# Placement of the late expert down-projection weights in the weight units, and the order of the prefetch for the second layer

A Trainium2 kernel in raw Bass, reviewed for correctness before it was run.

## The reference

~~~python
import math
import jax, jax.numpy as jnp
from jax import lax
import numpy as np
D_MODEL = 1024
BATCH = 1
SEQ = 256
DEPTH = 2
A_HEAD_DIM = 64
A_HEADS = D_MODEL // A_HEAD_DIM
DILATED_PAIRS = ((128, 1), (512, 4), (2048, 16))
DBLK = 128
MLA_HEADS = D_MODEL // 64
Q_RANK = 3 * D_MODEL // 8
KV_RANK = D_MODEL // 4
NOPE_DIM = 64
ROPE_DIM = 32
QK_DIM = NOPE_DIM + ROPE_DIM
V_DIM = 64
QBLK = 128
ROPE_THETA = 10000.0
N_EXPERTS = 64
N_GROUPS = 8
TOPK_GROUPS = 4
TOP_K = 6
EXPERT_DIM = D_MODEL // 4
SHARED_DIM = D_MODEL // 4
ROUTED_SCALE = 2.5
EXPERT_BLOCK = 256
NORM_EPS = 1e-6
kernel_name = 'yoco_dilated_mla_moe_adaln_block'
def _layer_split():
    n_a = (DEPTH + 1) // 2
    return n_a, DEPTH - n_a
def rms_norm(x, g):
    x32 = x.astype(jnp.float32)
    y = x32 * lax.rsqrt(jnp.mean(x32 * x32, axis=-1, keepdims=True) + NORM_EPS)
    return (y * g.astype(jnp.float32)).astype(x.dtype)
def apply_rope(t, pos):
    half = t.shape[-1] // 2
    inv = jnp.power(ROPE_THETA, -jnp.arange(half, dtype=jnp.float32) / half)
    ang = pos.astype(jnp.float32)[..., None] * inv
    cos = jnp.cos(ang)[:, :, None, :]
    sin = jnp.sin(ang)[:, :, None, :]
    t1 = t[..., :half].astype(jnp.float32)
    t2 = t[..., half:].astype(jnp.float32)
    return jnp.concatenate([t1 * cos - t2 * sin, t1 * sin + t2 * cos], axis=-1).astype(t.dtype)
def alibi_slopes(n_heads):
    return jnp.exp2(-8.0 * jnp.arange(1, n_heads + 1, dtype=jnp.float32) / n_heads)
def dilated_branch(q, k, v, pos, slopes, dil, span):
    B, S, H, Dh = q.shape
    L = S // dil
    nb = -(-L // DBLK)
    Lp = nb * DBLK
    def residues(t):
        return jnp.swapaxes(t.reshape((B, L, dil) + t.shape[2:]), 1, 2)
    def pad_len(t, front, back):
        widths = [(0, 0)] * t.ndim
        widths[2] = (front, back)
        return jnp.pad(t, widths)
    def key_windows(t):
        t = pad_len(t, DBLK, Lp - L).reshape((B, dil, nb + 1, DBLK) + t.shape[3:])
        return jnp.concatenate([t[:, :, :-1], t[:, :, 1:]], axis=3)
    qb = pad_len(residues(q), 0, Lp - L).reshape(B, dil, nb, DBLK, H, Dh)
    kw = key_windows(residues(k))
    vw = key_windows(residues(v))
    pr = residues(pos)
    pq = pad_len(pr, 0, Lp - L).reshape(B, dil, nb, DBLK)
    pk = key_windows(pr)
    s = jnp.einsum('brnqhd,brnkhd->brnhqk', qb, kw,
                   preferred_element_type=jnp.float32) * (Dh ** -0.5)
    rel = (pq[..., :, None] - pk[..., None, :]).astype(jnp.float32)
    s = s - slopes[:, None, None] * rel[:, :, :, None]
    a_idx = jnp.arange(DBLK)[:, None]
    c_idx = jnp.arange(2 * DBLK)[None, :]
    dist = a_idx - c_idx + DBLK
    key_idx = jnp.arange(nb)[:, None, None] * DBLK + c_idx[None] - DBLK
    valid = (dist >= 0) & (dist <= span) & (key_idx >= 0)
    s = jnp.where(valid[:, None], s, -jnp.inf)
    m = jnp.max(s, axis=-1, keepdims=True)
    p = jnp.exp(s - m)
    l = jnp.sum(p, axis=-1)
    o = jnp.einsum('brnhqk,brnkhd->brnqhd', p.astype(v.dtype), vw,
                   preferred_element_type=jnp.float32)
    o = o / jnp.moveaxis(l, 3, 4)[..., None]
    lse = jnp.moveaxis(m[..., 0] + jnp.log(l), 3, 4)
    def back(t):
        rest = t.shape[4:]
        t = t.reshape((B, dil, Lp) + rest)[:, :, :L]
        return jnp.swapaxes(t, 1, 2).reshape((B, S) + rest)
    return back(o), back(lse)
def dilated_attention(h, pos, w_qkv, q_norm, k_norm, w_o):
    B, S, _ = h.shape
    qkv = (h @ w_qkv).reshape(B, S, 3, A_HEADS, A_HEAD_DIM)
    q = rms_norm(qkv[:, :, 0], q_norm)
    k = rms_norm(qkv[:, :, 1], k_norm)
    v = qkv[:, :, 2]
    slopes = alibi_slopes(A_HEADS)
    outs, lses = [], []
    for win, dil in DILATED_PAIRS:
        o_b, lse_b = dilated_branch(q, k, v, pos, slopes, dil, win // dil)
        outs.append(o_b)
        lses.append(lse_b)
    wts = jax.nn.softmax(jnp.stack(lses), axis=0)
    o = jnp.einsum('gbsh,gbshd->bshd', wts, jnp.stack(outs))
    return o.reshape(B, S, A_HEADS * A_HEAD_DIM).astype(h.dtype) @ w_o
def shared_kv(x, c, pos, kv_ada_w, kv_ada_b, kv_norm_g, kv_w_down, kv_latent_norm,
              kv_w_uk, kv_w_uv, kv_k_norm):
    B, S, _ = x.shape
    mod = jax.nn.silu(c) @ kv_ada_w + kv_ada_b
    shift, scale = jnp.split(mod, 2, axis=-1)
    h = rms_norm(x, kv_norm_g) * (1.0 + scale[:, None]) + shift[:, None]
    down = h @ kv_w_down
    c_kv = rms_norm(down[..., :KV_RANK], kv_latent_norm)
    k_pe = down[..., KV_RANK:]
    k_nope = (c_kv @ kv_w_uk).reshape(B, S, MLA_HEADS, NOPE_DIM)
    v = (c_kv @ kv_w_uv).reshape(B, S, MLA_HEADS, V_DIM)
    k = jnp.concatenate(
        [k_nope, jnp.broadcast_to(k_pe[:, :, None, :], (B, S, MLA_HEADS, ROPE_DIM))], axis=-1)
    k = rms_norm(k, kv_k_norm)
    k = jnp.concatenate([k[..., :NOPE_DIM], apply_rope(k[..., NOPE_DIM:], pos)], axis=-1)
    return k, v
def mla_attention(h, k, v, pos, w_dq, q_latent_norm, w_uq, q_norm, w_o):
    B, S, _ = h.shape
    c_q = rms_norm(h @ w_dq, q_latent_norm)
    q = (c_q @ w_uq).reshape(B, S, MLA_HEADS, QK_DIM)
    q = rms_norm(q, q_norm)
    q = jnp.concatenate([q[..., :NOPE_DIM], apply_rope(q[..., NOPE_DIM:], pos)], axis=-1)
    nq = S // QBLK
    qb = jnp.moveaxis(q.reshape(B, nq, QBLK, MLA_HEADS, QK_DIM), 1, 0)
    key_pos = jnp.arange(S)
    def block(args):
        qi, start = args
        s = jnp.einsum('bqhd,bkhd->bhqk', qi, k,
                       preferred_element_type=jnp.float32) * (QK_DIM ** -0.5)
        mask = (start + jnp.arange(QBLK))[:, None] >= key_pos[None, :]
        p = jax.nn.softmax(jnp.where(mask, s, -jnp.inf), axis=-1)
        return jnp.einsum('bhqk,bkhd->bqhd', p.astype(v.dtype), v)
    o = lax.map(block, (qb, jnp.arange(nq) * QBLK))
    o = jnp.moveaxis(o, 0, 1).reshape(B, S, MLA_HEADS * V_DIM)
    return o @ w_o
def swiglu(x, w_gu, w_dn):
    g, u = jnp.split(x @ w_gu, 2, axis=-1)
    return (jax.nn.silu(g) * u) @ w_dn
def routed_experts(xf, idx, wts, w_gu, w_dn):
    N, D = xf.shape
    E = w_gu.shape[0]
    K = idx.shape[1]
    A = N * K
    e = idx.reshape(-1)
    tok = jnp.repeat(jnp.arange(N, dtype=jnp.int32), K)
    w = wts.reshape(-1)
    order = jnp.argsort(e, stable=True)
    e_s, tok_s, w_s = e[order], tok[order], w[order]
    counts = jnp.bincount(e, length=E)
    padded = ((counts + EXPERT_BLOCK - 1) // EXPERT_BLOCK) * EXPERT_BLOCK
    pad_end = jnp.cumsum(padded)
    pad_start = pad_end - padded
    raw_start = jnp.cumsum(counts) - counts
    dest = pad_start[e_s] + jnp.arange(A) - raw_start[e_s]
    nblk = (A + E * (EXPERT_BLOCK - 1) + EXPERT_BLOCK - 1) // EXPERT_BLOCK
    P = nblk * EXPERT_BLOCK
    buf_tok = jnp.full((P,), N, dtype=jnp.int32).at[dest].set(tok_s)
    buf_w = jnp.zeros((P,), jnp.float32).at[dest].set(w_s.astype(jnp.float32))
    blk_e = jnp.minimum(
        jnp.searchsorted(pad_end, jnp.arange(nblk) * EXPERT_BLOCK, side='right'), E - 1)
    x_pad = jnp.concatenate([xf, jnp.zeros((1, D), xf.dtype)], axis=0)
    def step(acc, inp):
        t, wb, ei = inp
        y = swiglu(x_pad[t], w_gu[ei], w_dn[ei])
        return acc.at[t].add(y.astype(jnp.float32) * wb[:, None]), None
    acc, _ = lax.scan(step, jnp.zeros((N + 1, D), jnp.float32),
                      (buf_tok.reshape(nblk, EXPERT_BLOCK), buf_w.reshape(nblk, EXPERT_BLOCK), blk_e))
    return acc[:N].astype(xf.dtype)
def moe_ffn(h, w_router, router_bias, w_gate_up, w_down, shared_gate_up, shared_down):
    B, S, D = h.shape
    xf = h.reshape(-1, D)
    N = xf.shape[0]
    scores = jax.nn.sigmoid(jnp.einsum('nd,de->ne', xf, w_router,
                                       preferred_element_type=jnp.float32))
    sel = scores + router_bias.astype(jnp.float32)
    grp = sel.reshape(N, N_GROUPS, N_EXPERTS // N_GROUPS)
    gscore = jnp.sum(lax.top_k(grp, 2)[0], axis=-1)
    _, gidx = lax.top_k(gscore, TOPK_GROUPS)
    gmask = jnp.sum(jax.nn.one_hot(gidx, N_GROUPS), axis=1) > 0
    emask = jnp.repeat(gmask, N_EXPERTS // N_GROUPS, axis=1)
    _, idx = lax.top_k(jnp.where(emask, sel, -jnp.inf), TOP_K)
    w = jnp.take_along_axis(scores, idx, axis=1)
    w = w / jnp.sum(w, axis=-1, keepdims=True) * ROUTED_SCALE
    routed = routed_experts(xf, idx, w, w_gate_up, w_down)
    shared = swiglu(xf, shared_gate_up, shared_down)
    return (routed + shared).reshape(B, S, D)
def setup_inputs(seed: int = 0) -> dict:
    key = jax.random.key(seed)
    ks = jax.random.split(key, 40)
    ctr = [0]
    def nxt():
        ctr[0] += 1
        return ks[ctr[0] - 1]
    f32 = jnp.float32
    D = D_MODEL
    n_a, n_b = _layer_split()
    def w(shape, fan_in, scale=1.0):
        return jax.random.normal(nxt(), shape, f32) * (scale * fan_in ** -0.5)
    def gain(shape):
        return 1.0 + 0.05 * jax.random.normal(nxt(), shape, f32)
    def small(shape, s):
        return s * jax.random.normal(nxt(), shape, f32)
    x = jax.random.normal(nxt(), (BATCH, SEQ, D), f32)
    c = jax.random.normal(nxt(), (BATCH, D), f32)
    pos = (jnp.arange(SEQ, dtype=jnp.int32)[None, :]
           + jax.random.randint(nxt(), (BATCH, 1), 0, 64, dtype=jnp.int32))
    return {
        'x': x, 'c': c, 'pos': pos,
        'ada_w': w((DEPTH, D, 6 * D), D, 0.5),
        'ada_b': small((DEPTH, 6 * D), 0.05),
        'norm1_g': gain((DEPTH, D)),
        'norm2_g': gain((DEPTH, D)),
        'a_w_qkv': w((n_a, D, 3 * A_HEADS * A_HEAD_DIM), D),
        'a_q_norm': gain((n_a, A_HEAD_DIM)),
        'a_k_norm': gain((n_a, A_HEAD_DIM)),
        'a_w_o': w((n_a, A_HEADS * A_HEAD_DIM, D), A_HEADS * A_HEAD_DIM),
        'kv_ada_w': w((D, 2 * D), D, 0.5),
        'kv_ada_b': small((2 * D,), 0.05),
        'kv_norm_g': gain((D,)),
        'kv_w_down': w((D, KV_RANK + ROPE_DIM), D),
        'kv_latent_norm': gain((KV_RANK,)),
        'kv_w_uk': w((KV_RANK, MLA_HEADS * NOPE_DIM), KV_RANK),
        'kv_w_uv': w((KV_RANK, MLA_HEADS * V_DIM), KV_RANK),
        'kv_k_norm': gain((QK_DIM,)),
        'b_w_dq': w((n_b, D, Q_RANK), D),
        'b_q_latent_norm': gain((n_b, Q_RANK)),
        'b_w_uq': w((n_b, Q_RANK, MLA_HEADS * QK_DIM), Q_RANK),
        'b_q_norm': gain((n_b, QK_DIM)),
        'b_w_o': w((n_b, MLA_HEADS * V_DIM, D), MLA_HEADS * V_DIM),
        'moe_w_router': w((DEPTH, D, N_EXPERTS), D),
        'moe_router_bias': small((DEPTH, N_EXPERTS), 0.01),
        'moe_w_gate_up': w((DEPTH, N_EXPERTS, D, 2 * EXPERT_DIM), D),
        'moe_w_down': w((DEPTH, N_EXPERTS, EXPERT_DIM, D), EXPERT_DIM),
        'moe_shared_gate_up': w((DEPTH, D, 2 * SHARED_DIM), D),
        'moe_shared_down': w((DEPTH, SHARED_DIM, D), SHARED_DIM),
    }
def reference(x, c, pos, ada_w, ada_b, norm1_g, norm2_g, a_w_qkv, a_q_norm, a_k_norm, a_w_o,
              kv_ada_w, kv_ada_b, kv_norm_g, kv_w_down, kv_latent_norm, kv_w_uk, kv_w_uv,
              kv_k_norm, b_w_dq, b_q_latent_norm, b_w_uq, b_q_norm, b_w_o, moe_w_router,
              moe_router_bias, moe_w_gate_up, moe_w_down, moe_shared_gate_up, moe_shared_down):
    n_a, _ = _layer_split()
    cond = jax.nn.silu(c)
    k_sh = None
    v_sh = None
    for l in range(DEPTH):
        mod = cond @ ada_w[l] + ada_b[l]
        sh1, sc1, g1, sh2, sc2, g2 = [m[:, None, :] for m in jnp.split(mod, 6, axis=-1)]
        if l == n_a:
            k_sh, v_sh = shared_kv(x, c, pos, kv_ada_w, kv_ada_b, kv_norm_g, kv_w_down,
                                   kv_latent_norm, kv_w_uk, kv_w_uv, kv_k_norm)
        h = rms_norm(x, norm1_g[l]) * (1.0 + sc1) + sh1
        if l < n_a:
            y = dilated_attention(h, pos, a_w_qkv[l], a_q_norm[l], a_k_norm[l], a_w_o[l])
        else:
            j = l - n_a
            y = mla_attention(h, k_sh, v_sh, pos, b_w_dq[j], b_q_latent_norm[j], b_w_uq[j],
                              b_q_norm[j], b_w_o[j])
        x = x + g1 * y
        h = rms_norm(x, norm2_g[l]) * (1.0 + sc2) + sh2
        x = x + g2 * moe_ffn(h, moe_w_router[l], moe_router_bias[l], moe_w_gate_up[l],
                             moe_w_down[l], moe_shared_gate_up[l], moe_shared_down[l])
    return x
_drawn_inputs = setup_inputs
def setup_inputs(seed=0):
    import zlib
    import numpy as np
    out = dict(_drawn_inputs(seed))
    spreads = {}
    factors = {'kv_norm_g': 4.284,
     'kv_latent_norm': 3.358,
     'kv_k_norm': 5.584,
     'b_q_latent_norm': 4.97,
     'b_q_norm': 7.57}
    for name, (base, spread) in spreads.items():
        noise = np.random.default_rng([zlib.crc32(name.encode()), seed]).standard_normal(out[name].shape)
        drawn = base * np.exp(spread * noise) if base else spread * noise
        out[name] = __import__('jax').numpy.asarray(drawn.astype(out[name].dtype))
    for name, factor in factors.items():
        out[name] = (out[name] * factor).astype(out[name].dtype)
    return out
~~~

## The kernel before

This version passed the check below.

Parts that the change does not touch are left out, as marked.

~~~python
import itertools
from contextlib import ExitStack
import numpy as np
import concourse.bass as bass
from concourse import mybir
P = 128
F32 = mybir.dt.float32
F32R = mybir.dt.float32r
I32 = mybir.dt.int32
ALU = mybir.AluOpType
ACT = mybir.ActivationFunctionType
AX_X = mybir.AxisListType.X
N = 256
NT = N // P
D = 1024
KT = D // P
H = 16
HD = 64
QR = 384
KVR = 256
ROPE = 32
QK = HD + ROPE
QW = 4 * QK
E = 64
G = 8
TOPG = 4
TOPK = 6
FE = 256
ROUTED_SCALE = 2.5
THETA = 10000.0
EPS = 1e-6
C = 64
ADA = 4 * 512
FIXED = 5
OVER = 32
ITEMS = E + OVER
MASKED = -1e30
ORDER_PS, TABT_PS, PLACES, AT_PS, OVER_PS = 1, 2, 3, 4, 5
FLAGS_SB, TABT_SB, ONEHOT_SB = 1, 2, 3
PI = float(np.float32(3.1415925))
RING = 5
CH = 2048
SC = 3 * P
PASSES, PARTS, RANK_OF = [], [], []
def add_pass(*parts):
    tiles, groups, at = [], [], 0
    tile = min(C, *[width for _, width in parts])
    for rank, width in parts:
        position = len(RANK_OF)
        RANK_OF.append(rank)
        if groups and groups[-1][3] == width:
            groups[-1][2] += 1
        else:
            groups.append([at, position, 1, width])
        for s0 in range(0, width, tile):
            w = min(tile, width - s0)
            tiles.append((at, w, position, s0))
            at += w
    PASSES.append(tiles)
    PARTS.append(groups)
LAST_WIDE = FIXED + 17
def plan_passes():
    wide, narrow = itertools.count(FIXED + 1), itertools.count(LAST_WIDE + 1)
    add_pass((0, 64), (1, 64))
    add_pass((2, 64), (3, 64))
    add_pass((4, 64), (next(narrow), 32), (next(narrow), 32))
    for kind in "qqpqpqpqpxqpqpmpqpq":
        if kind == "q":
            add_pass(*[(next(narrow), 32) for _ in range(4)])
        elif kind == "p":
            add_pass(*[(next(wide), 64) for _ in range(2)])
        elif kind == "m":
            add_pass((next(wide), 64), (next(narrow), 32), (next(narrow), 32))
        else:
            add_pass((FIXED, 96), (E - 1, 32))
plan_passes()
NP = len(PASSES)
SHARED_UP, SHARED_DOWN, RESIDUAL = 4, 6, 17
WHOLE, WHOLE_FROM = 2, 5
def positions(p):
    return sorted({position for _, _, position, _ in PASSES[p]})
PASS_OF = {j: p for p in range(NP) for j in positions(p)}
def weight_items(p):
    js = positions(p)
    if WHOLE_FROM <= p < NP - 1:
        return [("gu", j, WHOLE) for j in js] + [("dn", j, 0) for j in js]
    return [("gu", j, half) for half in range(2) for j in js] + [("dn", j, 0) for j in js]
EARLY_UNITS = ((("dn", 2, 0), 8), (("gu", 1, 0), 9), (("gu", 0, 1), 0), (("gu", 1, 1), 1), (("gu", 2, 0), 2), (("gu", 3, 0), 3),
               (("dn", 0, 0), 10), (("dn", 1, 0), 11))
LATE_UNITS = ((("gu", 0, 0), 18), (("gu", 2, 1), 4), (("gu", 3, 1), 5), (("gu", 4, 0), 6), (("gu", 4, 1), 7))
LAST_UNITS = ((("dn", 3, 0), 12), (("dn", 4, 0), 14))
UNITS = 19
ROWS_UNIT, RING_UNIT = 18, 17
ROUTER_UNIT, HT_UNIT, SECOND_UNIT = 16, 13, 15
PAIRS = 7
SHARED = ("dn", "shared", 0)
def reading_order():
    turns = []
    for p in range(NP):
        if p == SHARED_UP:
            turns.append("shared_up")
        turns += [("gu", p, 0), ("gu", p, 1)]
        if p:
            turns += [("dn", p - 1)] if p == 1 else []
            turns.append(("dn", p))
        if p == SHARED_DOWN:
            turns.append("shared_down")
    return turns
def units_of(item, unit):
    u = unit[item]
    return (u, u + 1) if item[0] == "gu" and item[2] == WHOLE else (u,)
def assign_units():
    turn_of = {turn: i for i, turn in enumerate(reading_order())}
    def turn_read(item):
        kind, j, half = item
        if item == SHARED:
            return turn_of["shared_down"]
        return turn_of[("gu", PASS_OF[j], min(half, 1)) if kind == "gu" else ("dn", PASS_OF[j])]
    unit = dict(EARLY_UNITS + LATE_UNITS + LAST_UNITS)
    users = {u: [item] for item, u in unit.items()}
    signals = {u: [item] for item, u in unit.items()}
    free = {u: turn_read(item) for item, u in unit.items() if u != ROWS_UNIT}
    free.update({SECOND_UNIT: turn_of["shared_up"], HT_UNIT: turn_of["shared_up"], ROUTER_UNIT: -1, RING_UNIT: -1})
    loads = []
    for p in range(2, NP):
        loads.append([item for item in weight_items(p) if item not in unit] + ([SHARED] if p == SHARED_DOWN - 1 else []))
        for item in loads[-1]:
            if item[0] == "gu" and item[2] == WHOLE:
                u = min(range(0, 2 * PAIRS, 2), key=lambda u: (max(free[u], free[u + 1]), u))
            elif WHOLE_FROM <= p < NP - 1:
                u = min(free, key=lambda u: (free[u], u < 2 * PAIRS, u))
            else:
                u = min(free, key=lambda u: (free[u], u))
            unit[item] = u
            for v in units_of(item, unit):
                users.setdefault(v, []).append(item)
                free[v] = turn_read(item)
            signals.setdefault(u, []).append(item)
    return unit, users, signals, loads
UNIT, USERS, SIGNALS, LOADS = assign_units()
CO, _at = {}, 0
for _name, _n in (("ident", P), ("ones", P), ("quarters", 4), ("strips", 1), ("eps", 1), ("halfpi", 1),
                  ("tri", P), ("logcount", SC), ("causal", SC), ("slot1", 96), ("iota", OVER), ("inv", ROPE // 2), ("row", 1),
                  ("bonus_row", E), ("bonus_col", 1), ("rank_of", E)):
    CO[_name] = (_at, _at + _n)
    _at += _n
NCONST = _at
NCONST_A = CO["tri"][0]
VR, _at = {}, 0
for _name, _n in (("ada_b", 96), ("norm1_g", 16), ("norm2_g", 16), ("kv_ada_b", 16), ("kv_norm_g", 8),
                  ("b_q_latent_norm", 3), ("kv_latent_norm", 2), ("a_q_norm", 1),
                  ("a_k_norm", 1), ("b_q_norm", 1), ("kv_k_norm", 1)):
    VR[_name] = (_at, _at + _n)
    _at += _n
NROWS = _at
NROWS_B = NROWS - P
def constants():
    c = np.zeros((P, NCONST), np.float32)
    q = np.arange(P)[:, None]
    k = np.arange(P)[None, :]
    def put(name, value):
        c[:, CO[name][0]:CO[name][1]] = value
    put("ident", q == k)
    put("tri", q < k)
    put("ones", 1.0)
    dist = np.concatenate([q - k, q + P - k, q - k], axis=1)
    seen = (dist <= 128).astype(np.int64) + (dist % 4 == 0) + (dist % 16 == 0)
    put("logcount", np.where((dist >= 0) & (seen > 0), np.log(np.maximum(seen, 1)), MASKED))
    put("causal", np.where(dist >= 0, 0.0, MASKED))
    put("slot1", np.arange(1, 97)[None, :])
    first = lambda e: E - 1 - e + 32768 * np.maximum(FIXED - e, 0)
    put("bonus_row", first(np.arange(E))[None, :])
    put("bonus_col", np.where(q < E, first(q), 0))
# ... lines 174 to 182 left out
def build(nc: bass.Bass, t: dict, out: bass.AP):
    with ExitStack() as ctx:
        sems = {}
        def sem(name):
            if name not in sems:
                sems[name] = ctx.enter_context(nc.semaphore(name))
            return sems[name]
        def sb(name, shape, dt=F32, scope=ctx):
            return scope.enter_context(nc.sbuf_tensor(name, shape, dt))
        bank = [ctx.enter_context(nc.psum_tensor(f"bank{i}", [P, 512], F32)) for i in range(8)]
# ... lines 193 to 226 left out
        with ExitStack() as att:
# ... lines 228 to 250 left out
            with ExitStack() as second:
# ... lines 252 to 256 left out
                def in_kT(*shape):
                    n = int(np.prod(shape))
                    v = flat_kT[:, at[0]:at[0] + n]
                    at[0] += n
                    names = "abcd"[:len(shape)]
                    return v.rearrange(f"p ({' '.join(names)}) -> p {' '.join(names)}", **dict(zip(names, shape)))
                lat_kv = in_kT(NT, KVR)
                lat_q = in_kT(NT, QR)
# ... lines 265 to 321 left out
        def rows_loads():
            loads_a, loads_b = [], []
            for name in ("ada_b", "norm1_g", "norm2_g", "kv_ada_b", "kv_norm_g", "b_q_latent_norm", "kv_latent_norm"):
                r0, r1 = VR[name]
                src = t[name]
                if len(src.shape) == 2:
                    src = src.rearrange("l (k p) -> (l k) p", p=P)
                else:
# ... lines 330 to 332 left out
            for name, n, reps in (("a_q_norm", HD, 2), ("a_k_norm", HD, 2), ("b_q_norm", QK, 1), ("kv_k_norm", QK, 1)):
                src = t[name] if len(t[name].shape) == 2 else t[name].rearrange("(a n) -> a n", a=1)
                r = VR[name][0] - P
                for rep in range(reps):
                    loads_b.append((rows_b[r:r + 1, rep * n:rep * n + n], src))
            return loads_a, loads_b
        ROWS_A, ROWS_B = rows_loads()
# ... lines 340 to 348 left out
        ADA_IN_WO = (3, 5)
        ADA_TURN = {1: 4, 2: 5, 6: 6, 3: 7, 4: 8, 5: 9}
        AMP_TURN = {1: 5, 2: 7, 3: 8}
        SUMS_TURN = {1: 1, 2: 2, 3: 3, 4: 5, 5: 6}
        PART_SUMS = 4
        ROW_TURN = {1: 1, 2: 2, 6: 3, 3: 4, 4: 6, 5: 7}
        PART_ROW = 5
        GATES_BY = {1: 0, 2: 2, 6: 4, 4: 4, 3: 4, 5: 6}
        GATE_GROUP = (1, 2, 4, 5)
        for g in (1, 2, 6):
            ada_chunks(g, 0, KT)
        for l in range(2):
            if l == 1:
                kvd = by_rows(t["kv_w_down"])
                dq = by_rows(t["b_w_dq"][0])
                chunk(("dq", 1, 1), dq[:, KT // 2:KT, :], KT // 2, QR)
                chunk(("dq", 1, 0), dq[:, 0:KT // 2, :], KT // 2, QR)
                chunk(("uk", 1, 0), by_rows(t["kv_w_uk"]), 2, D)
                chunk(("kvd", 1, 1), kvd[:, KT // 2:KT, :], KT // 2, KVR + ROPE)
                chunk(("kvd", 1, 0), kvd[:, 0:KT // 2, :], KT // 2, KVR + ROPE)
                chunk(("uv", 1, 0), by_rows(t["kv_w_uv"]), 2, D)
            wo = by_rows(t["a_w_o"][0] if l == 0 else t["b_w_o"][0])
            sgu = by_rows(t["moe_shared_gate_up"][l])
            def wo_chunk(j):
                chunk(("wo", l, j), wo[:, :, j * 256:(j + 1) * 256], KT, 256)
            def sgu_chunk(j):
                chunk(("sgu", l, j), sgu[:, :, j * 256:(j + 1) * 256], KT, 256)
            g = ADA_IN_WO[l]
            ada_chunks(g, 0, 2)
            wo_chunk(0)
            ada_chunks(g, 2, 3)
            wo_chunk(1)
            if l == 0:
                ada_chunks(g, 3, 5)
                wo_chunk(2)
                ada_chunks(g, 5, 6)
                sgu_chunk(0)
                ada_chunks(g, 6, KT)
                sgu_chunk(1)
            else:
                ada_chunks(g, 3, 4)
                wo_chunk(2)
                ada_chunks(g, 4, KT)
                sgu_chunk(0)
                sgu_chunk(1)
        number = {c[0]: i for i, c in enumerate(chunks)}
        def ring_of(i):
            return (i + 4) % RING
        whole_at = [w.rearrange("p k n -> p (k n)") for w in w_gu_0 + w_gu_1]
        whole_at += [w_gu_x[:, :, :].rearrange("p h n -> p (h n)"), w_dn_both[:, :, :, :].rearrange("p u f d -> p (u f d)"),
                     xn_hT[:, :, :].rearrange("p h n -> p (h n)")]
        unit_at, xg = [], []
        for l in range(2):
            a, b = (ring_of(number[("sgu", l, j)]) for j in range(2))
            free = [r for r in range(RING) if r not in (a, b)]
            halves = [w[:, h * KT // 2:(h + 1) * KT // 2, :].rearrange("p k n -> p (k n)") for w in w_gu_0 + w_gu_1 for h in range(2)]
            unit_at.append(halves + [w_gu_x[:, h, :] for h in range(2)] + [w.rearrange("p f n -> p (f n)") for w in w_dn_0]
                           + [xn_hT[:, 0, :], xn_hT[:, 1, :], ring[:, a, :], ring[:, b, :],
                              gate_all[:, 0:2, :].rearrange("p a d -> p (a d)"), ring[:, free[0], :], w_gu_y[:, :]])
            xg.append([ring[:, r, :].rearrange("p (k c) -> p k c", k=KT) for r in free[1:]])
            if l == 0:
                xg_rings = free[1:]
                unit_of_ring = {free[0]: RING_UNIT, a: 14, b: SECOND_UNIT}
        ADA_4_UNIT = (13, 16, 9, 7, 11, 5, 6, 8)
        ADA_4_ON_PE = (1, 2, 0)
        ADA_4_PE, ADA_4_ACC = len(ADA_4_ON_PE), 4
        ada_4 = [unit_at[1][u] for u in ADA_4_UNIT]
        UQ_UNIT = (0, 1, 2, 10)
        uq_w = [unit_at[1][u][:, 0:3 * QW].rearrange("p (k n) -> p k n", k=3) for u in UQ_UNIT]
        def wait_between(eng, u):
            eng.wait_ge(sem(f"unit_in{u}"), 16 * (len(SIGNALS[u]) + 1))
        def gu_item(j, half):
            return ("gu", j, half) if ("gu", j, half) in UNIT else ("gu", j, WHOLE)
        def gu_half(l, j, half):
            item = gu_item(j, half)
            return unit_at[l][UNIT[item] + (half if item[2] == WHOLE else 0)].rearrange("p (k n) -> p k n", k=KT // 2)
        def down_of(l, item):
            return unit_at[l][UNIT[item]].rearrange("p (f n) -> p f n", f=FE // P)
        def wait_unit(eng, l, item):
            u = UNIT[item]
            eng.wait_ge(sem(f"unit_in{u}"), 16 * (l * (len(SIGNALS[u]) + (u in ADA_4_UNIT + UQ_UNIT)) + SIGNALS[u].index(item) + 1))
        def wait_read(eng, l, item):
            kind, j, half = item
            if item == SHARED:
                eng.wait_ge(sem("shared_done"), l + 1)
            elif kind == "gu":
                eng.wait_ge(sem(f"gu_done{l}"), 2 * PASS_OF[j] + 1 + min(half, 1))
            else:
                eng.wait_ge(sem(f"down_done{l}"), 2 * PASS_OF[j] + 2)
        def slot(name):
            i = number[name]
            _, _, k, n = chunks[i]
            return ring[:, ring_of(i), 0:k * n].rearrange("p (k n) -> p k n", k=k)
        def freed(eng, name):
            i = number[name]
            eng.wait_ge(sem(f"chunk_used{ring_of(i)}"), i // RING + 1)
        wo_last = xn[:, :, :].rearrange("p t d -> p (t d)").rearrange("p (k n) -> p k n", k=KT)
        squares = qT[:, 8:16, :].rearrange("p k n -> p (k n)").rearrange("p (i d) -> p i d", i=4)
        part_sums = small[:, 40:48].rearrange("p (t c) -> p t c", t=NT)
        def ring_pair(r):
            return ring[:, r:r + 2, :].rearrange("p a (k s n) -> p (a k) s n", s=2, n=N)
        def as_block(w):
            return w[:, :, :].rearrange("p a n -> p (a n)").rearrange("p (k s n) -> p k s n", s=2, n=N)
        ada_0 = [ring_pair(0), ring_pair(2), as_block(w_gu_1[1]), as_block(kT)]
        qkv_rows = [qkv_w[j // 2][:, :, :].rearrange("p k n -> p (k n)")[:, (j % 2) * CH:(j % 2 + 1) * CH]
                    .rearrange("p (k n) -> p k n", k=2) for j in range(4)]
        row_of = {g: late_row if g in ADA_IN_WO else ada_row for g in ADA_TURN}
        WO_BANK = (7, 0, 1, 4)
        def piece_sem(n):
            return (4, 16) if n == 2 else (n - 3, 32)
        QKV_BANK = (0, 1, 2, 3, 6)
        XT_BANK = (4, 5, 6, 4)
        GU_BANK = [{1: 2, 2: 4}.get(p, 5) for p in range(NP)]
# ... lines 462 to 468 left out
        def _(sp):
# ... lines 470 to 487 left out
            def unit_load(l, item, e=None):
                kind, j, half = item
                u = UNIT[item]
                for v in units_of(item, UNIT):
                    before = USERS[v].index(item) - 1
                    if before >= 0:
                        wait_read(sp, l, USERS[v][before])
                    elif v == 12:
                        sp.wait_ge(sem("xT_ps"), 4 * (2 * l + 2))
                    elif v == 14:
                        freed(sp, ("sgu", l, 0))
                    elif v in (SECOND_UNIT, HT_UNIT):
                        freed(sp, ("sgu", l, 1))
                    elif v == ROUTER_UNIT:
                        sp.wait_ge(sem("logits"), l + 1)
                if item == SHARED:
                    dst, src = down_of(l, item), by_rows(t["moe_shared_down"][l])
                elif kind == "gu" and half == WHOLE:
                    dst, src = whole_at[u // 2].rearrange("p (k n) -> p k n", k=KT), gu_src[l](e)
                elif kind == "gu":
                    dst, src = gu_half(l, j, half), gu_src[l](e)[:, half * KT // 2:(half + 1) * KT // 2, :]
                else:
# ... lines 510 to 524 left out
            order = [c[0] for c in chunks]
            cut = [number[("dq", 1, 1)], len(order)]
            done = 0
            for l in range(2):
# ... lines 529 to 583 left out
                else:
# ... lines 585 to 589 left out
                    fixed_loads(1, EARLY_UNITS[1:2])
                    load_chunks(order[done:done + 2])
                    sp.wait_ge(sem("ada_4_used"), KT - ADA_4_PE)
                    fixed_loads(1, EARLY_UNITS[0:1])
                    load_chunks(order[done + 2:done + 5])
                    done += 5
                    sp.wait_ge(sem("qk_ss"), 1)
                    wo_last_load(1)
                    for j, i in enumerate((2, 3, 4, 6)):
                        sp.wait_ge(sem("uq_ps"), j + 1)
                        fixed_loads(1, EARLY_UNITS[i:i + 1])
                    sp.wait_ge(sem("ada_sums"), SUMS_TURN[4])
                    fixed_loads(1, EARLY_UNITS[7:8])
                    load_chunks(order[done:cut[l]])
                    done = cut[l]
                sp.wait_ge(sem("x_part"), 8 * l + 4)
                if l == 0:
                    sp.wait_ge(sem("ada_sums"), SUMS_TURN[3])
                else:
                    sp.wait_ge(sem("gate_ps"), 8)
                fixed_loads(l, LATE_UNITS)
                fixed_loads(l, LAST_UNITS)
                sp.wait_ge(sem("order"), l + 1)
                for items in LOADS:
                    index = {j: sp.value_load(tab_i[0:1, j:j + 1], min_val=0, max_val=E - 1)
                             for j in sorted({j for _, j, _ in items if j != "shared"})}
                    for item in items:
                        if items is LOADS[-1] and item[0] == "dn":
                            last_down(l, item, index[item[1]], 0)
                        else:
                            unit_load(l, item, index.get(item[1]))
                    if items is LOADS[-1]:
                        for item in items:
                            if item[0] == "dn":
                                last_down(l, item, index[item[1]], 1)
                def ada_4_load(k):
                    u = ADA_4_UNIT[k]
                    wait_read(sp, 0, USERS[u][-1])
                    sp.dma_start(ada_4[k].rearrange("p (a n) -> p a n", a=1),
                                 t["ada_w"][1].rearrange("(p k) n -> p k n", k=KT)[:, k:k + 1, ADA:2 * ADA])\
                      .then_inc(sem(f"unit_in{u}"), 16)
                def unit_ring_load(name):
                    wait_read(sp, 0, USERS[unit_of_ring[ring_of(number[name])]][-1])
                    load_chunks([name])
                if l == 0:
                    ada_4_load(1)
                    ada_4_load(2)
                    unit_ring_load(("kvd", 1, 0))
                    sp.wait_ge(sem("gu_done0"), 2 * (NP - 2))
                    load_chunks([("kvd", 1, 1)])
                    ada_4_load(3)
                    ada_4_load(6)
                    ada_4_load(7)
                    ada_4_load(0)
                    unit_ring_load(("dq", 1, 0))
                    unit_ring_load(("dq", 1, 1))
                sp.wait_ge(sem("table"), l + 1)
                sp.wait_ge(sem(f"gu_done{l}"), 2 * NP)
                sp.wait_ge(sem(f"down_done{l}"), 2 * NP)
                trips = sp.value_load(tab_i[0:1, ITEMS:ITEMS + 1], min_val=NP, max_val=NP + OVER // 2)
                with sp.If(trips > NP):
                    with sp.Fori(NP, trips) as p:
                        sp.wait_ge(sem(f"gu_done{l}"), 2 * p)
                        sp.wait_ge(sem(f"down_done{l}"), 2 * p)
                        for u in range(2):
                            e = sp.value_load(tab_i[0:1, bass.ds(2 * p + (E + u - 2 * NP), 1)], min_val=0, max_val=E - 1)
                            sp.dma_start(w_gu_0[u][:, :, :], gu_src[l](e)).then_inc(sem(f"over_in{l}"), 16)
                            sp.dma_start(w_dn_0[u], dn_src[l](e)).then_inc(sem(f"over_in{l}"), 16)
                if l == 0:
                    sp.wait_ge(sem("routed"), 4)
                    ada_4_load(4)
                    ada_4_load(5)
                    load_chunks([("uk", 1, 0)])
                    for j, u in enumerate(UQ_UNIT):
                        sp.dma_start(uq_w[j], by_rows(t["b_w_uq"][0])[:, :, j * QW:(j + 1) * QW])\
                          .then_inc(sem(f"unit_in{u}"), 16)
                    done += RING
            for half in range(2):
                c = slice(half * 512, (half + 1) * 512)
                sp.wait_ge(sem("x_part"), 13 + half)
                sp.wait_ge(sem("x_act"), 1 + half)
                sp.dma_start(out[0].rearrange("(t p) d -> p t d", p=P)[:, :, c], x[:, :, c]).then_inc(sem("stored"), 16)
            sp.wait_ge(sem("stored"), 32)
        @block.tensor
        def _(pe):
            def use(name):
                i = number[name]
                pe.wait_ge(sem(f"chunk_in{ring_of(i)}"), 16 * (i // RING + 1))
                return slot(name)
            def used(name, ins):
                ins.then_inc(sem(f"chunk_used{ring_of(number[name])}"), 1)
            def mm(o, a, b, first, last):
                return nc.tensor.matmul(o, a, b, start=first, stop=last)
            def tr(o, a, rows=P):
                return nc.tensor.transpose(o, a, const("ident")[0:rows, 0:rows])
            def fill(n, w=None, b=5):
                w = cst if w is None else w
                for _ in range(n):
                    mm(bank[b][:, 0:N], w[:, 0:P], w[:, 0:N], True, True)
            def ada_4_steps():
                for k in ADA_4_ON_PE:
                    wait_between(pe, ADA_4_UNIT[k])
                    for q in range(4):
                        last = mm(bank[7][32 * q:32 * q + 1, :], csilu[:, k:k + 1], ada_4[k][:, q * 512:(q + 1) * 512],
                                  k == ADA_4_ON_PE[0], k == ADA_4_ON_PE[-1])
                last.then_inc(sem("ada_sums"), 1)
            def norm_transposes(n):
                if n == 2:
                    ada_4_steps()
                if n != 3:
                    fill(1)
                for j in range(4):
                    if j % 2 == 0:
                        pe.wait_ge(sem("xn_ready"), 2 * n + 1 + j // 2)
                    for kk in range(2):
                        for ti in range(NT):
                            k = 2 * j + kk
                            last = tr(bank[j][:, kk * N + ti * P:kk * N + (ti + 1) * P], xn[:, ti, k * P:(k + 1) * P])
                    last.then_inc(sem("xT_ps"), 1)
            def ada_columns(g, b=7):
                pe.wait_ge(sem("row_sb"), ROW_TURN[g] + 1)
                for m in range(4):
                    last = mm(bank[b][:, m:m + 13:4], row_of[g][:, m * P:(m + 1) * P], const("quarters"), True, True)
                last.then_inc(sem("ada_ps"), 1)
            def ada_sums(g):
                pe.wait_ge(sem("mod_sb"), ADA_TURN[g])
                pe.wait_ge(sem("gate_sb"), GATES_BY[g])
                if g == 4:
                    pe.wait_ge(sem("ada_4_used"), KT - ADA_4_PE)
                else:
                    freed(pe, ("ada", g, KT - 1))
                if g in ADA_IN_WO:
                    pe.wait_ge(sem("x_part"), 8 * ADA_IN_WO.index(g) + 1)
                sums = ada_4[ADA_4_ACC] if g == 4 else acc
                for q in range(4):
                    last = mm(bank[7][32 * q:32 * q + 1, :], const("ones")[:, 0:1], sums[:, q * 512:(q + 1) * 512], True, True)
                last.then_inc(sem("ada_sums"), 1)
            def ada_steps(g, k0, k1):
                for k in range(k0, k1):
                    w = use(("ada", g, k))
                    for q in range(4):
                        last = mm(bank[7][32 * q:32 * q + 1, :], csilu[:, k:k + 1], w[:, 0, q * 512:(q + 1) * 512], k == 0,
                                  k == KT - 1)
                    used(("ada", g, k), last)
            def gate_half(n, half, b=7):
                g = GATE_GROUP[n]
                q = 2 * (n % 2) + half
                if n != 1:
                    pe.wait_ge(sem("mod_sb"), ADA_TURN[g] + 1)
                if n != 1 and b == 7:
# ... lines 740 to 751 left out
            def attention(l, q_of, k_of):
                heads, pairs = H * l, H // 2 * l
                def scores(g):
                    if g >= 2:
                        pe.wait_ge(sem("s_ready"), heads + 2 * g - 2)
                    elif l == 1 and g == 1:
                        pe.wait_ge(sem("mT_act"), 8)
                        pe.wait_ge(sem("mT_dve"), 8)
# ... lines 760 to 845 left out
            def experts(l):
# ... lines 847 to 897 left out
                def gate_up(p, halves=(0, 1)):
                    if p >= 3:
                        pe.wait_ge(sem(f"st_ready{l}"), p)
                    for half in halves:
                        pe.wait_ge(sem(f"xg_ready{l}"), 1 + half if p == 0 else 2 * (p // 2) + 2)
                        for j in positions(p):
                            if half == 0 or gu_item(j, half)[2] != WHOLE:
                                wait_unit(pe, l, gu_item(j, half))
                        for kk in range(KT // 2):
# ... lines 907 to 935 left out
                def down(p):
                    pe.wait_ge(sem(f"hhT_sb{l}"), p + 1)
                    for j in positions(p):
                        wait_unit(pe, l, ("dn", j, 0))
                    if p == NP - 1:
                        for f in range(2):
                            if f == 1:
                                pe.wait_ge(sem("last_in"), 16 * len(positions(p)) * (l + 1))
                            for half in range(2):
                                for c0, w, j, _ in PASSES[p]:
                                    last = mm(bank[6 + half][c0:c0 + w, :], hhT[:, f, c0:c0 + w],
                                              down_of(l, ("dn", j, 0))[:, f, half * 512:(half + 1) * 512], f == 0, f == 1)
                                if f == 1:
                                    last.then_inc(sem(f"down_done{l}"), 1)
                        return
                    for half in range(2):
                        if half == 1 and 2 <= p < NP - 2:
                            pe.wait_ge(sem(f"xg_ready{l}"), p + 3)
                        for f in range(2):
                            for c0, w, j, _ in PASSES[p]:
                                last = mm(bank[6 + half][c0:c0 + w, :], hhT[:, f, c0:c0 + w],
                                          down_of(l, ("dn", j, 0))[:, f, half * 512:(half + 1) * 512], f == 0, f == 1)
                        last.then_inc(sem(f"down_done{l}"), 1)
                def shared_down():
# ... lines 960 to 1029 left out
                for p in range(2, NP):
# ... lines 1031 to 1034 left out
                    if p == 2:
                        gate_up(p, (1,))
                    elif p == NP - 1:
                        gate_up(p, (0,))
                    else:
# ... lines 1040 to 1102 left out
            def qkv_block(j, cs):
                pe.wait_ge(sem("hT_dve"), j + 1)
                pe.wait_ge(sem(f"qkv_in{j}"), 16)
                for c in cs:
# ... lines 1107 to 1111 left out
                    if j == 3:
                        last.then_inc(sem("qkv_ps"), 1)
                    elif c == 3:
                        last.then_inc(sem("qkv_rows_used"), 1)
            pe.wait_ge(sem("bank_zero"), 3)
            fill(12, gate_all[:, 0, :])
            pe.wait_ge(sem("const_in"), 16)
            pe.wait_ge(sem("rows_in"), 16 * len(ROWS_A))
            tr(bank[0][:, 0:P], rows_a[:, :]).then_inc(sem("vcol_ps"), 1)
            fill(5)
# ... lines 1122 to 1129 left out
            for j in range(4):
# ... lines 1131 to 1138 left out
                if j > 0:
                    qkv_block(j, (3,))
            pe.wait_ge(sem("rows_b_in"), 16 * len(ROWS_B))
            nc.tensor.transpose(bank[5][:, 0:NROWS_B], rows_b[0:NROWS_B, :], const("ident")[0:NROWS_B, 0:NROWS_B])\
                .then_inc(sem("vcol_ps"), 1)
# ... lines 1144 to 1194 left out
            for j in range(2):
                pe.wait_ge(sem("hT_dve"), 7 + j)
                pe.wait_ge(sem("hT_act"), 3 + j)
                down_half("kvd", j, hkvT, 4, KVR + ROPE)
            pe.wait_ge(sem("row_sb"), PART_ROW + 1)
            pe.wait_ge(sem("hT_dve"), 10)
            pe.wait_ge(sem("hT_act"), 6)
            down_half("dq", 0, hT, 6, QR)
            pe.wait_ge(sem("lat_n"), 1)
            for kk in range(2):
                for ti in range(NT):
                    last = tr(bank[0][:, kk * N + ti * P:kk * N + (ti + 1) * P], lat_kv[:, ti, kk * P:(kk + 1) * P])
            last.then_inc(sem("latT_ps"), 1)
            down_half("dq", 1, hT, 6, QR)
            pe.wait_ge(sem("latT_sb"), 1)
            w_uk = use(("uk", 1, 0))
# ... lines 1211 to 1232 left out
            MT_BANK = ((0, 2), (1, 3), (0, 2), (1, 3), (0, 2), (1, 3), (4, 5), (6, 3))
            for g in range(8):
                pe.wait_ge(sem("qk_norm"), g // 2 + 2)
                if g == 6:
                    pe.wait_ge(sem("up_dve"), 2)
                for side, (src, b) in enumerate(zip((q_sb, k_sb), MT_BANK[g])):
                    if g >= 2:
                        pe.wait_ge(sem("mT_act" if side == 0 else "mT_dve"), g - 1)
# ... lines 1241 to 1256 left out
        def _(act):
            A = ["act", 0, act]
# ... lines 1259 to 1269 left out
            def norm_root(n):
                if n == 0:
                    act.wait_ge(sem("x_in"), 16)
                    act.wait_ge(sem("const_in"), 16)
                    for ti in range(NT):
                        link(A, nc.scalar.activation(hT[:, 0:D // N, :].rearrange("p k n -> p (k n)"), x[:, ti, :], ACT.Square,
                                                     accum_out=small[:, ti:ti + 1]))
                elif n == 2:
                    for half in range(2):
                        for ti in range(NT):
# ... lines 1280 to 1349 left out
            def experts(l):
# ... lines 1351 to 1380 left out
                for p in range(NP):
                    if p >= 2:
                        silu(p, GU_BANK[p])
                    if p == 0:
                        y_high(0)
                        gathered(1, 0, (4, 2))
                    elif p == 1:
                        gathered(1, 1, (4, 3))
                    elif p < NP - 2:
                        gathered(p // 2 + 1, p % 2)
                    if p:
# ... lines 1392 to 1440 left out
            copy(ada_row[:, :], bank[7][:, :]).then_inc(sem("row_sb"), 1)
            after(("kvd", 1, 1))
            for ti in range(NT):
                nc.scalar.activation(junk[:, 512 + ti * ROPE:512 + (ti + 1) * ROPE], bank[4 + ti][:, KVR:KVR + ROPE], ACT.Square,
# ... lines 1445 to 1451 left out
            last.then_inc(sem("latT_sb"), 1)
            after(("dq", 1, 1))
            for ti in range(NT):
                link(A, nc.scalar.activation(junk[:, 0:QR], bank[6 + ti][:, 0:QR], ACT.Square, accum_out=small[:, 10 + ti:11 + ti]))
# ... lines 1456 to 1498 left out
        def _(dve):
            V = ["dve", 0, dve]
# ... lines 1501 to 1533 left out
            def ada_4_step(k):
                wait_between(dve, ADA_4_UNIT[k])
                acc_4, w = ada_4[ADA_4_ACC], ada_4[k]
                if k == ADA_4_PE:
                    ins = v.tensor_scalar(w, w, csilu[:, k:k + 1], None, ALU.mult)
                elif k == ADA_4_ACC:
                    ins = v.scalar_tensor_tensor(out=acc_4, in0=w, scalar=csilu[:, k:k + 1], in1=ada_4[ADA_4_PE], op0=ALU.mult,
                                                 op1=ALU.add)
                else:
                    ins = v.scalar_tensor_tensor(out=acc_4, in0=w, scalar=csilu[:, k:k + 1], in1=acc_4, op0=ALU.mult, op1=ALU.add)
                ins.then_inc(sem("ada_4_used"), 1)
                dve.wait_ge(sem("ada_4_used"), k + 1 - ADA_4_PE)
            def norm_scale(n):
                if n:
# ... lines 1548 to 1852 left out
            BY_DVE = {c: chunks_1_2[c + 1:c + 2] for c in range(4)}
# ... lines 1854 to 1903 left out
            ada_4_step(4)
            after(("kvd", 1, 1))
            dve.wait_ge(sem("lat_rt"), 1)
            for ti in range(NT):
# ... lines 1908 to 1923 left out
            def rotate(a, b, fs, shape):
                names = "abc"[:len(shape) - 1]
                sizes = dict(zip(names, shape[1:]))
                r = [rt[:, n, 0:int(np.prod(shape[1:]))].rearrange(f"p ({' '.join(names)}) -> p {' '.join(names)}", **sizes)
                     for n in range(4)]
                for n, (m, f) in enumerate(zip((a, b, a, b), fs)):
                    last = v.tensor_tensor(r[n], m, f, ALU.mult)
                link(V, last)
# ... lines 1932 to 1935 left out
            ada_4_step(6)
            after(("dq", 1, 1))
            latent_norm(1, lat_q, 16, 6, QR)
            ada_4_step(7)
# ... lines 1940 to 1997 left out
_INS = ["x", "c", "pos", "ada_w", "ada_b", "norm1_g", "norm2_g", "a_w_qkv", "a_q_norm", "a_k_norm", "a_w_o", "kv_ada_w",
# ... lines 1999 to 2001 left out
def kernel(**inputs):
# ... lines 2003 to 2006 left out
    for name in _INS + ["consts"]:
        a = np.ascontiguousarray(constants() if name == "consts" else inputs[name])
        arrays[f"in_{name}"] = a
        tensors[name] = nc.dram_tensor(f"in_{name}", a.shape, mybir.dt.from_np(a.dtype), kind="ExternalInput").ap()
    out = nc.dram_tensor("out", (1, N, D), F32, kind="ExternalOutput").ap()
# ... lines 2012 to 2015 left out
~~~

## The change

The down weights of positions 49 to 59 get fixed weight units through `AT_END`, in place of the greedy choice. The hT unit and the router unit are then released after the second-to-last pass, and the last pass keeps its down weights in unit 12 and the ring units. The three modulation rows that TensorE sums (`ada_4` rows 0, 1, 2) can therefore be fetched together while the last pass still runs. The remaining prefetch is reordered to follow the new release times, and TensorE accumulates the rows in plain order 0, 1, 2.

~~~diff
--- before.py
+++ after.py
@@ -92,8 +92,10 @@
 UNITS = 19
 ROWS_UNIT, RING_UNIT = 18, 17
 ROUTER_UNIT, HT_UNIT, SECOND_UNIT = 16, 13, 15
 PAIRS = 7
+AT_END = {("dn", j, 0): u for j, u in zip(range(49, 60), (12, SECOND_UNIT, 14, HT_UNIT, ROUTER_UNIT, RING_UNIT, 14, 12, SECOND_UNIT, HT_UNIT,
+                                                           ROUTER_UNIT))}
 SHARED = ("dn", "shared", 0)
 def reading_order():
     turns = []
     for p in range(NP):
@@ -124,9 +126,11 @@
     loads = []
     for p in range(2, NP):
         loads.append([item for item in weight_items(p) if item not in unit] + ([SHARED] if p == SHARED_DOWN - 1 else []))
         for item in loads[-1]:
-            if item[0] == "gu" and item[2] == WHOLE:
+            if item in AT_END:
+                u = AT_END[item]
+            elif item[0] == "gu" and item[2] == WHOLE:
                 u = min(range(0, 2 * PAIRS, 2), key=lambda u: (max(free[u], free[u + 1]), u))
             elif WHOLE_FROM <= p < NP - 1:
                 u = min(free, key=lambda u: (free[u], u < 2 * PAIRS, u))
             else:
@@ -409,10 +413,9 @@
             if l == 0:
                 xg_rings = free[1:]
                 unit_of_ring = {free[0]: RING_UNIT, a: 14, b: SECOND_UNIT}
         ADA_4_UNIT = (13, 16, 9, 7, 11, 5, 6, 8)
-        ADA_4_ON_PE = (1, 2, 0)
-        ADA_4_PE, ADA_4_ACC = len(ADA_4_ON_PE), 4
+        ADA_4_PE, ADA_4_ACC = 3, 4
         ada_4 = [unit_at[1][u] for u in ADA_4_UNIT]
         UQ_UNIT = (0, 1, 2, 10)
         uq_w = [unit_at[1][u][:, 0:3 * QW].rearrange("p (k n) -> p k n", k=3) for u in UQ_UNIT]
         def wait_between(eng, u):
@@ -631,19 +634,18 @@
                 def unit_ring_load(name):
                     wait_read(sp, 0, USERS[unit_of_ring[ring_of(number[name])]][-1])
                     load_chunks([name])
                 if l == 0:
-                    ada_4_load(1)
-                    ada_4_load(2)
-                    unit_ring_load(("kvd", 1, 0))
+                    for k in range(ADA_4_PE):
+                        ada_4_load(k)
                     sp.wait_ge(sem("gu_done0"), 2 * (NP - 2))
                     load_chunks([("kvd", 1, 1)])
                     ada_4_load(3)
+                    unit_ring_load(("kvd", 1, 0))
+                    unit_ring_load(("dq", 1, 0))
+                    unit_ring_load(("dq", 1, 1))
                     ada_4_load(6)
                     ada_4_load(7)
-                    ada_4_load(0)
-                    unit_ring_load(("dq", 1, 0))
-                    unit_ring_load(("dq", 1, 1))
                 sp.wait_ge(sem("table"), l + 1)
                 sp.wait_ge(sem(f"gu_done{l}"), 2 * NP)
                 sp.wait_ge(sem(f"down_done{l}"), 2 * NP)
                 trips = sp.value_load(tab_i[0:1, ITEMS:ITEMS + 1], min_val=NP, max_val=NP + OVER // 2)
@@ -686,13 +688,13 @@
                 w = cst if w is None else w
                 for _ in range(n):
                     mm(bank[b][:, 0:N], w[:, 0:P], w[:, 0:N], True, True)
             def ada_4_steps():
-                for k in ADA_4_ON_PE:
+                for k in range(ADA_4_PE):
                     wait_between(pe, ADA_4_UNIT[k])
                     for q in range(4):
                         last = mm(bank[7][32 * q:32 * q + 1, :], csilu[:, k:k + 1], ada_4[k][:, q * 512:(q + 1) * 512],
-                                  k == ADA_4_ON_PE[0], k == ADA_4_ON_PE[-1])
+                                  k == 0, k == ADA_4_PE - 1)
                 last.then_inc(sem("ada_sums"), 1)
             def norm_transposes(n):
                 if n == 2:
                     ada_4_steps()
~~~

## The check

The check is the build for the chip, then a run in the instruction-level simulator with its race detector on. The run must end, and the outputs must be finite and agree with the reference within bounds. The ways it can end:

A. it passes
B. a data race: two accesses to the same memory (SBUF, PSUM or DRAM) that nothing orders, a PSUM bank conflict among them
C. a semaphore race: a wait that different increments can meet, or an increment or clear that is not ordered with a wait and can change what the wait sees
D. deadlock or hang: instructions wait on each other for ever, whether the build finds the cycle, the simulator stops, or the run times out
E. NaN or inf turns up in an output or on the way
F. wrong values: finite, but they differ from the reference by more than the check allows
G. a read of memory that was never written or still holds another tile's data, or an access out of bounds
H. the build refuses the kernel: no space, an operand or instruction that the hardware rules do not allow, or a check of the builder such as low-precision accumulation
I. the chip stops the program with an error

## The review, before the run

**Passes.** `plan_passes` gives NP = 22. Positions 49–51 are pass 17, 52–53 pass 18, 54–57 pass 19, 58–59 pass 20 and 60–63 pass 21. `range(49, 60)` and the tuple both have 11 entries, and no pass pins two of its items to one unit. A duplicate within a pass would make a load wait for its own reader.

**Assignment worked through `assign_units`.** After pass 16 the last read turns are:
- units 0–5: 48; units 6–9: 51; units 10–11: 52
- units 12–13: 48; units 14–17: 49

The new placement from there:
- Pass 17: whole gate/up on (0,1), (2,3), (4,5); down on 12, 15, 14, whose previous readers are in pass 15.
- Pass 18: gate/up on (6,7), (8,9); down on 13, 16, previous readers in pass 15.
- Pass 19: gate/up on (10,11), (0,1), (2,3), (4,5); down on 17 (previous reader pass 15) and on 14, 12, 15 (pass 17).
- Pass 20: gate/up on (6,7), (8,9); down on 13, 16, previous readers in pass 18.
- Pass 21: gate/up halves on 0–5, 10, 11; down on 12, 14, 15, 17, previous readers in pass 19.

**Deadlock on the in-order SP queue.** Every pinned load waits for a reader at least two passes back, whose weights SP has already issued. No whole gate/up item lands on (12,13) after the pins. The net effect against the old plan is that units 13 and 15 swap roles at the end.

**Semaphore counts.** `SIGNALS[13]` becomes dn 52 and dn 58. `wait_between` then waits for 48 on `unit_in13`. Layer 1 adds `len(SIGNALS[u]) + 1`, which covers the ada_4 load. Unit 15 is not in `ADA_4_UNIT` or `UQ_UNIT`, so it needs no extra count. Each reload of a unit first waits for its previous reader, so two loads never share a unit's semaphore in flight.

**Early reuse of units 13, 16 and 9.** `wait_read(sp, 0, USERS[u][-1])` resolves to `down_done0` ≥ 42, `down_done0` ≥ 42 and `gu_done0` ≥ 42. The last pass uses none of these units. Unit 13 is hT. The old plan held live weights or ada_4 row 0 there through the same window, so no scratch writer of hT can be active then. Layer 1 writes hT from transposes that follow `ada_4_steps` on PE.

**Ring chunks.** kvd(1,0), dq(1,0) and dq(1,1) land on the rings of units 15, 14 and 17. All three now wait for `down_done0` ≥ 44. PE reaches that only after `last_in`, so both halves of the last down weights have been loaded and read. kvd(1,1) goes to the gather ring of passes 18–19 and still waits for `gu_done0` ≥ 40. Each ring has its own `chunk_in`, so issue order across rings does not matter.

**Later prefetch of rows 6 and 7.** They now sit behind waits for pass 21. This would hang only if DVE wanted them before finishing its pass-21 work. `ada_4_step(6)` and `(7)` stand in layer 1's latent code. DVE's steps are chained by `ada_4_used`, and rows 4 and 5 already wait for `routed`.

**PE accumulation.** Start is k == 0 and stop is k == 2, on the same four quadrants of bank 7. `ada_sums` is incremented after the last matmul, so any wait on it covers all three units, including unit 9, which is now read last. Only the fp32 summation order changes.

**Shapes.** Units 12–17 are all 2048 wide, enough for a down weight. The overflow loop uses `w_gu_0` and `w_dn_0`; rows 4 and 5 still load after it.

**Least trusted.** The hidden bodies of `last_down` and the layer-1 SP waits before unit 9 is reloaded deserve the least trust. So does any omitted use of `ADA_4_ON_PE`, which would now be an undefined name. The visible code gives no sign of a dependence on the old units.

Chances: A 91, B 3, C 1, D 2, E 0, F 1, G 1, H 1, I 0.
Forecast: A

## The result

The version passed the check. It also gave the right result on a Trainium2 chip.

## An earlier try

An earlier version of this change deadlocked:

~~~text
DeadlockException: Deadlock detected!
simulate(): machine quiescent with 52 timeline(s) still parked — deadlock:
  core 0 I-10851: parked on SemWait { wait: SyncWait { sync_type: semaphore, id: 152, ant_name: Some("down_done0"), wait_mode: sem_ge_imm, wait_value: Some(39), wait_reg: None }, receive_overhead_ns: 7 }
  core 0 I-10853: parked on DeviceAcquire { device: Engine { engine: DVE, component: WAIT_STAGE }, role: OTHER, parts: DeviceParts { mask: 65535, mode: 0 } }
  core 0 I-10855: parked on DeviceAcquire { device: Engine { engine: DVE, component: WAIT_STAGE }, role: OTHER, parts: DeviceParts { mask: 65535, mode: 0 } }
  core 0 I-10857: parked on DeviceAcquire { device: Engine { engine: DVE, component: WAIT_STAGE }, role: OTHER, parts: DeviceParts { mask: 65535, mode: 0 } }
  core 0 I-10859: parked on DeviceAcquire { device: Engine { engine: DVE, component: WAIT_STAGE }, role: OTHER, parts: DeviceParts { mask: 65535, mode: 0 } }
  core 0 I-11954: parked on SemWait { wait: SyncWait { sync_type: semaphore, id: 96, ant_name: Some("barrier_Pool_Activation_PE_DVE_SP_gather"), wait_mode: sem_ge_imm, wait_value: Some(4), wait_reg: None }, receive_overhead_ns: 8 }
[cut]
~~~

From that version to this one:

~~~diff
--- before.py
+++ after.py
@@ -87,19 +87,20 @@
     return [("gu", j, half) for half in range(2) for j in js] + [("dn", j, 0) for j in js]
 EARLY_UNITS = ((("dn", 2, 0), 8), (("gu", 1, 0), 9), (("gu", 0, 1), 0), (("gu", 1, 1), 1), (("gu", 2, 0), 2), (("gu", 3, 0), 3),
                (("dn", 0, 0), 10), (("dn", 1, 0), 11))
 LATE_UNITS = ((("gu", 0, 0), 18), (("gu", 2, 1), 4), (("gu", 3, 1), 5), (("gu", 4, 0), 6), (("gu", 4, 1), 7))
 LAST_UNITS = ((("dn", 3, 0), 12), (("dn", 4, 0), 14))
 UNITS = 19
 ROWS_UNIT, RING_UNIT = 18, 17
 ROUTER_UNIT, HT_UNIT, SECOND_UNIT = 16, 13, 15
 PAIRS = 7
-AT_END = {("dn", 50, 0): SECOND_UNIT, ("dn", 52, 0): HT_UNIT, ("dn", 57, 0): SECOND_UNIT, ("dn", 58, 0): HT_UNIT}
+AT_END = {("dn", j, 0): u for j, u in zip(range(49, 60), (12, SECOND_UNIT, 14, HT_UNIT, ROUTER_UNIT, RING_UNIT, 14, 12, SECOND_UNIT, HT_UNIT,
+                                                           ROUTER_UNIT))}
 SHARED = ("dn", "shared", 0)
 def reading_order():
     turns = []
     for p in range(NP):
         if p == SHARED_UP:
             turns.append("shared_up")
         turns += [("gu", p, 0), ("gu", p, 1)]
         if p:
             turns += [("dn", p - 1)] if p == 1 else []
~~~

## Which parts matter

Each of these was run through the same check:

- the change without its part at lines 128 to 128 (from `if item[0] == "gu" and item[2] == WHOLE:`) of the kernel before: passed the check
- the change without its part at lines 413 to 414 (from `ADA_4_ON_PE = (1, 2, 0)`) of the kernel before: passed the check

## Why

**Unit placement.** The risk sits in two lines of `unit_load`. One is `before = USERS[v].index(item) - 1`, and the other is the `wait_read` on that earlier user. The first is worked out when the kernel is built, and the wait runs on SP before the load. If two down items of one pass share a unit, the second load waits for a read that needs that same load.

The new `AT_END` names a unit for every down item of passes 17 to 20 (positions 49 to 59). Per pass the pins are 12, 15, 14; then 13, 16; then 17, 14, 12, 15; then 13, 16. No unit repeats within a pass. The previous reader of each is at least two passes back. Walking `assign_units` puts no whole gate/up item on pair (12,13) after pass 15. The last pass takes 12, 14, 15 and 17 for its down weights.

**The earlier try is the small slip.** It pinned only 50, 52, 57 and 58, again with no unit pinned twice within a pass. The greedy `min(free, ...)` cannot see a later item's pin:
- In pass 17, item 51 takes unit 13, which is still free at turn 48.
- In pass 18, item 53 takes 14.
- In pass 19, item 54 takes 16 and item 55 takes 17.
- For item 56, units 12 and 15 both stand at turn 55. The key `u < 2 * PAIRS` prefers 15, and item 57 is then pinned to 15 as well.

In SP's order the load of dn 56 comes first. The load of dn 57 follows and waits for `down_done0` ≥ 2·19+2 = 40. On PE, `down(19)` waits on every down item of the pass, dn 57 included, before its first matmul increments `down_done0`. The count therefore stays at 38. The message shows a wait parked at `wait_value: Some(39)`, which is the first half of pass 19. SP's and PE's own waits are not in the printed part of the message. That half of the cycle rests on the walk above.

**The placement is not needed for correctness.** Without the `AT_END` branch the kernel also passed. The old plan then puts dn 61 on unit 13, so `ada_4_load(0)` waits for `down_done0` ≥ 44 ahead of the other prefetches. This is harmless, because every layer-0 weight load of the 22 passes is already issued by then. Waits and counts both come from `USERS` and `SIGNALS`, so they move with the plan.

**Prefetch.** With the pins, rows 0, 1 and 2 wait for `down_done0` ≥ 42, `down_done0` ≥ 42 and `gu_done0` ≥ 42. Chunks kvd(1,0), dq(1,0) and dq(1,1) sit on the rings of units 15, 14 and 17, so all three wait for `down_done0` ≥ 44. For unit 13, `SIGNALS` holds dn 52 and dn 58, so `wait_between` waits for 48, which includes the row load.

**PE sum.** The loop and its flags changed together: start is `k == 0` and stop is `k == ADA_4_PE - 1`. Had the start stayed on row 1 with the loop in order 0, 1, 2, row 0 would have been lost. By the Trainium skill's page "PSUM — Partial Sum Buffer", a first-matmul flag clears the written-bits and overwrites. That variant was not run. The run that kept `ADA_4_ON_PE = (1, 2, 0)` kept a name that the loop and its flags no longer read, and `ADA_4_PE`, its length, was still 3. It says nothing about summation order.

**Not settled.** No run above shows timing, so whether the prefetch became faster is open. The new prefetch order and the loop edits were not run apart from each other.

## On a chip

The version also gave the right result on a Trainium2 chip, so the result of that run is settled. One simulator run shows one timing of the reordered loads; the Trainium skill's page "DMA: Bandwidth & Descriptors" says only a DMA's full completion count shows that its data has landed. The printed `wait_between` waits for such full counts, each unit on its own semaphore.

## The review in hindsight

The forecast was right. The deciding step was the full walk of `assign_units` over passes 17 to 21, together with the sentence "A duplicate within a pass would make a load wait for its own reader." That is the cycle the walk of the earlier try leads to, with dn 56 and dn 57 both on unit 15 in pass 19.

One step is weaker on its own than it reads. "no pass pins two of its items to one unit" was also true of the four-pin version, which hung because a greedy choice met a pin. Here the check rules out a shared unit among the down items of passes 17 to 20, because all of them are pinned. The review also closed the gate/up side with "No whole gate/up item lands on (12,13) after the pins".

The counts it gave agree with the code: 48 on `unit_in13`, and 42 and 44 on `down_done0`. The doubt about a leftover use of `ADA_4_ON_PE` was fair, and the build and run closed it.

## What to carry to other kernels

When fixed choices are mixed into a greedy allocator, walk the whole plan and compare all items of one group, pinned and greedy together. The greedy part can take the very slot that a later pin names. If a load first waits for the slot's previous reader, two items in one slot form a deadlock when the read of the first cannot finish before the second is loaded. For a semaphore that starts at 0 and that only the passes raise, in pass order and by the same amount each, the value of a parked wait, less one, divided by the increments per pass and rounded down, points to the pass (counted from 0) whose increment is missing or still to come.
